# A change to a kernel

A Trainium2 kernel in raw Bass. Each change is traced through the code before it is run; then its result is given, and at the end why.

## The inputs

From the reference program:

~~~python
D_MODEL = 1024
BATCH = 1
SEQ = 256
DEPTH = 1
CONV_A_WIDTH = 512
CONV_A_K = 3
DN_HEADS = 8
DN_DK = 128
DN_DV = 128
DN_CONV_K = 5
CHUNK = 64
DN_QK = DN_HEADS * DN_DK
DN_VW = DN_HEADS * DN_DV
N_BRANCH = 2
D_FF = 2816
N_MOD = 9
EPS = 1e-6
SPLIT_SIZES = (
    CONV_A_WIDTH,
    CONV_A_WIDTH,
    CONV_A_WIDTH,
    2 * DN_QK + DN_VW,
    DN_VW,
    4 * DN_HEADS,
    N_BRANCH * D_MODEL,
)
IN_COLS = sum(SPLIT_SIZES)
SPLIT_OFFSETS = tuple(int(v) for v in np.cumsum(SPLIT_SIZES)[:-1])
DEPTH_2 = 2
N_META = 16
RMS_EPS = 1e-6
D_FF_2 = 4 * D_MODEL
N_EVEN = (DEPTH_2 + 1) // 2
N_ODD = DEPTH_2 // 2
RWKV_HEAD = 64
RWKV_WIDTH = D_MODEL // 2
RWKV_HEADS = RWKV_WIDTH // RWKV_HEAD
DECAY_RANK = 64
ICLR_RANK = 64
GATE_RANK = 128
GN_EPS = RWKV_HEAD * 1e-5
POOL_WIDTH = D_MODEL - RWKV_WIDTH
POOL_WINDOWS = (2, 4, 8, 16)
POOL_GROUPS = len(POOL_WINDOWS)
POOL_GROUP_W = POOL_WIDTH // POOL_GROUPS
EVEN_IN = SHIFT_WIDTH + POOL_WIDTH
DIFF_HEADS = 8
SUBLN_EPS = 1e-5
def setup_inputs(seed=0):
    out = dict(first_inputs(seed))
    for name, value in second_inputs(seed + 1).items():
        if name != "x":
            out[name + "_2"] = value
    return out
def setup_inputs(seed=0):
    import zlib
    import numpy as np
    out = dict(_drawn_inputs(seed))
    spreads = {}
    factors = {'norm_ffn1': 4.367,
     'dn_norm': 35.334,
     'norm_ffn2': 29.41,
     'ev_w_up_2': 2.985,
     'ev_a0_2': 3.246,
     'ev_k_k_2': 102.653,
     'ev_ln_b_2': 3.651,
     'norm_mix': 3.01}
    for name, (base, spread) in spreads.items():
        noise = np.random.default_rng([zlib.crc32(name.encode()), seed]).standard_normal(out[name].shape)
        drawn = base * np.exp(spread * noise) if base else spread * noise
        out[name] = __import__('jax').numpy.asarray(drawn.astype(out[name].dtype))
    for name, factor in factors.items():
        out[name] = (out[name] * factor).astype(out[name].dtype)
    return out
~~~

## The kernel

This version passes the check below. Parts that the changes do not touch are left out, as marked.

~~~python
from contextlib import ExitStack
import numpy as np
import concourse.bass as bass
from concourse import mybir
F32 = mybir.dt.float32
F32R = mybir.dt.float32r
ALU = mybir.AluOpType
ACT = mybir.ActivationFunctionType
AX = mybir.AxisListType
P = 128
D = 1024
DT = D // P
T1 = 256
META = 16
T2 = T1 + META
# ... lines 16 to 19 left out
HEADS = 8
SLAB_K = 8
SLAB_N = 256
# ... lines 23 to 32 left out
RW = 4
# ... lines 34 to 36 left out
def each_pair(eng, pairs, unroll, body, peeled=0):
# ... lines 38 to 49 left out
    def __init__(self, name, pairs, kts, pick, rs=1, taker="dve", ada0=None, flat=False):
        self.name, self.pairs, self.kts, self.pick, self.rs = name, pairs, kts, pick, rs
        self.g = len(kts)
        self.ada0, self.flat = ada0, flat
        self.taker, self.r0, self.s0, self.o0, self.t0, self.other = taker, 0, 0, 0, 0, None
# ... lines 55 to 59 left out
        self.taken = {"act": 0, "dve": 0}
    def add(self, sec, between=()):
        sec.r0, sec.s0, sec.o0 = len(self.raw), self.s, self.o
        sec.t0 = self.taken[sec.taker]
# ... lines 64 to 102 left out
        return tiles_of(arrays[name][0])[:, :, order[n] * SLAB_N:(order[n] + 1) * SLAB_N]
    return pick
# ... lines 105 to 111 stand in the diff
ADA_SLABS, UPFRONT, BESIDE_UP, BESIDE_CA = 36, 8, FF1T, 2
ADA_IN_MIX = (UPFRONT + BESIDE_UP) // 2
# ... lines 114 to 123 left out
    S = {}
    def add(name, pairs, pick, kts=K8, between=(), **kw):
        S[name] = plan.add(Section(name, pairs, kts, pick, **kw), between)
# ... lines 127 to 184 left out
def constants():
# ... lines 186 to 198 left out
    place, cols, at0 = {}, [], 0
# ... lines 200 to 214 left out
def build(nc, t, plan, S, const_cols, place):
    with ExitStack() as ctx:
        def sb(name, shape, dt=F32, c=ctx):
            return c.enter_context(nc.sbuf_tensor(name, shape, dt))
# ... lines 219 to 243 left out
        x_hi = sb("x_hi", [P, DT, T2], F32R)
# ... lines 245 to 259 left out
        banks = [ctx.enter_context(nc.psum_tensor(f"bank{i}", [P, 512], F32)) for i in range(8)]
        def const(name, rows=P):
            a, b = place[name]
            return cst[0:rows, a:b]
# ... lines 264 to 270 left out
        def col(name, i, n=1):
            v, row = vcol[name]
            return vec[:, v, row + i:row + i + n]
# ... lines 274 to 277 left out
        act_took = sem("act_took")
# ... lines 279 to 284 left out
        def link(eng, who, ins):
            steps[who] += 1
            ins.then_inc(step[who], 1)
            eng.wait_ge(step[who], steps[who])
# ... lines 289 to 296 left out
        def load(sp, r, r_at, sec, g):
            cols = sec.kts[g] * SLAB_N
# ... lines 299 to 328 left out
        def following(sec, i, U, u, g, last):
            if g + 1 < sec.g:
                return sec, g + 1, numbers(sec, i, U, u, g + 1)
            if not last:
                return sec, 0, numbers(sec, i, U, u + 1, 0)
            k = order.index(sec) + 1
            return (order[k], 0, numbers(order[k], None, 0, 0, 0)) if k < len(order) else None
# ... lines 336 to 343 left out
        def split_lo(dve, nxt):
            if nxt is None:
                return
            sec, g, (r, r_at, s, s_at, landed) = nxt
            kt = sec.kts[g]
            dve.wait_ge(hi_done, s + 1)
            nc.vector.tensor_tensor(w_lo[:, s_at % 2, 0:kt], raw[:, r_at % RING, 0:kt],
                                    w_hi[:, s_at % 2, 0:kt].bitcast(F32), ALU.subtract).then_inc(raw_used, 1)
# ... lines 352 to 358 left out
        def act_pairs(act, sec, take, peeled=1, ahead=False, whole=True):
            U = unroll_of(sec)
            def body(i, u, last):
                for g in range(sec.g):
                    if not (ahead and i is None and u == 0 and g == 0):
                        split_hi(act, following(sec, i, U, u, g, last))
                    if g == 0 and (i is not None or u):
                        take(i, u - 1, U)
            each_pair(act, sec.pairs, U, body, peeled=peeled)
            if whole:
                take(None, sec.pairs - 1, U)
# ... lines 370 to 384 left out
        def out_bank(sec, u, j):
            return banks[2 * ((sec.o0 + u) % 2) + j]
        def keep_busy(stationary, moving, times, bank=7):
            for _ in range(times):
                nc.tensor.matmul(banks[bank][:, 0:moving.shape[-1]], stationary, moving, start=True, stop=True)
        def pe_pairs(pe, sec, xh, xl, L, after=None, norm=None, tile_ready=None, U=2, busy=0, begun=(), by_tiles=False, busy_bank=7, lead=None, phases=None):
# ... lines 391 to 437 left out
        def taken(eng, sec, i, u, U):
            eng.wait_ge(took[sec.taker], at(i, U, sec.t0 + u + 3))
        def outputs_ready(eng, sec, i, u, U):
            s = at(i, U * sec.g, sec.s0 + (u + 1) * sec.g - 1)
            eng.wait_ge(slab_done, s + 3)
# ... lines 443 to 447 left out
        def dve_ada(dve, blk, b, half, r, r_at, landed, k0=0, k1=KA, odd=stat_odd):
# ... lines 449 to 496 left out
        class Norm:
# ... lines 498 to 507 left out
            def square(self, act, u, sq):
                nc.scalar.activation(sq[:, 2 * u:2 * u + 2], self.src[:, 2 * u:2 * u + 2], ACT.Square).then_inc(n_sq, 1)
# ... lines 510 to 521 left out
            def fold(self, dve, u, sq):
# ... lines 523 to 527 left out
                pair = sq[:, 2 * u - 2:2 * u]
# ... lines 529 to 668 left out
        class Inverse:
# ... lines 670 to 698 left out
            def product(self, bank, col0, left, right):
                half = self.W // 2
                for k in range(self.nh):
                    for rows in self.quads:
                        mm = nc.tensor.matmul(bank[rows, col0 + k * half:col0 + (k + 1) * half], left(rows, k), right(rows, k), start=True, stop=True)
# ... lines 704 to 711 stand in the diff
                for c in range(2):
                    pe.wait_ge(self.on.p_done, self.at0["p"] + self.nth(l, c))
                    if l and not self.turned(l):
                        self.product(self.y_banks[c], 256, lambda rows, k: self.y[rows, c, k, 0:self.W], self.part(self.prod, l, c, self.source))
                    self.product(self.y_banks[c], 0, lambda rows, k: self.prod[rows, c, k, 0:self.W], self.part(self.y, l, c, self.target)).then_inc(self.on.yu_ready, 1)
            def cross_p(self, pe):
                e, o = self.cross_rows()
                for c in range(2):
                    pe.wait_ge(self.on.y_done, self.at0["y"] + self.nth(self.levels, c))
# ... lines 721 to 723 left out
            def cross_y(self, pe):
                e, o = self.cross_rows()
                for c in range(2):
                    pe.wait_ge(self.on.p_done, self.at0["p"] + self.nth(self.levels, c))
                    for k in range(self.nh):
                        mm = nc.tensor.matmul(self.y_banks[c][e, k * QUAD:(k + 1) * QUAD], self.prod[o, c, k], self.y[o, c, k], start=True, stop=True)
                    mm.then_inc(self.on.yu_ready, 1)
# ... lines 731 to 766 left out
            def begin(self, dve):
# ... lines 768 to 779 left out
                for c in range(2):
                    y = self.y[rows, c, :, 0:self.W]
                    for r in self.quads:
                        mask = masks[r, 0, self.target, 0:half][:, None, :, None].broadcast_to([self.W, self.nh, half, 1])
# ... lines 784 to 791 left out
            def begin_chunk(self, dve, c):
# ... lines 793 to 796 left out
                for r in self.quads:
                    mask = masks[r, 0, self.target, 0:half][:, None, :, None].broadcast_to([self.W, self.nh, half, 1])
# ... lines 799 to 805 left out
            def masked(self, dve, l):
                half, a0, rows, b = self.W // 2, self.at0, slice(0, self.C), 1 << l
                masks = const("levels").rearrange("p (l f n) -> p l f n", l=LEVELS, f=2)
                mask = masks[rows, l, self.flip, 0:half].rearrange("p (n b) -> p n b", b=b)[:, None].broadcast_to([self.C, self.nh, half // b, b])
# ... lines 810 to 813 left out
            def grow(self, dve, l):
                a0, rows, b = self.at0, slice(0, self.C), 1 << l
                for c in range(2):
                    x, y = self.x[rows, c, :, 0:self.W], self.y[rows, c, :, 0:self.W]
                    part = joined(x, l, self.source)
# ... lines 819 to 824 left out
                    part = joined(y, l, self.target)
# ... lines 826 to 836 left out
        class Quarters:
# ... lines 838 to 845 left out
            def on_pe(self, pe, upto):
                for m in range(self.done["pe"], upto):
                    p, j, k0 = m // 4, m // 2 % 2, 4 * (m % 2)
# ... lines 849 to 897 left out
        def swiglu(ups, down, gate, norm, then, first=False):
# ... lines 899 to 903 left out
            with ExitStack() as c:
# ... lines 905 to 913 left out
                with nc.Block() as block:
# ... lines 915 to 920 left out
                    def _(act):
# ... lines 922 to 935 left out
                        def square(i, u, U):
                            taken(act, down, None, u, 0)
                            then.square(act, u, sq)
# ... lines 939 to 1016 left out
        def heads4(bank):
            return bank[:].rearrange("p (h n) -> p h n", h=4)
# ... lines 1019 to 1037 left out
        small = sem("mix_small")
# ... lines 1039 to 1117 left out
                def rows_out(n):
                    act.wait_ge(rows_ready, n + 1)
                    act.wait_ge(end_exp if n in KEYS else kr_done, 1)
                    rows = banks[4 + n % 2][:].rearrange("p (c h n) -> p c h n", c=2, h=2)
                    for c in range(2):
                        for hh in range(2):
                            head = 2 * (n % 4) + hh
                            if n in KEYS:
                                ins = nc.scalar.activation(k_end[:, c, head], rows[:, c, hh], ACT.Copy, scale=g_end[:, c, c, head:head + 1])
                            else:
                                ins = nc.scalar.activation(v_rows[:, c, head], rows[:, c, hh], ACT.Copy, scale=k_root[:, 4, c, head:head + 1])
                    ins.then_inc(rows_taken, 1)
# ... lines 1130 to 1327 left out
        STEP_BANKS = {0: ((6, 7),) * 6, 1: ((6, 7), (2, 3), (6, 7), (4, 5), (2, 3), (6, 7))}
# ... lines 1329 to 1563 left out
                def outputs(d, c, n):
                    for half in range(2):
                        dve.wait_ge(o_ready, 4 * d + 2 * (c != d) + half + 1)
                        o = o_sum[:, 4 * half:4 * half + 4, c * P:(c + 1) * P]
                        bank = heads4(banks[STEP_BANKS[d][n][half]])
                        if d == 0:
                            nc.vector.tensor_copy(o, bank).then_inc(o_done, 1)
                        else:
                            nc.vector.tensor_tensor(o, o, bank, ALU.add).then_inc(o_done, 1)
# ... lines 1573 to 1648 left out
        with nc.Block() as block:
# ... lines 1650 to 1656 left out
            def _(act):
                def square(n):
                    if n >= 2:
                        act.wait_ge(on_sum, n - 1)
                    nc.scalar.activation(osq[:, 2 * (n % 2):2 * (n % 2) + 2], o_sum[:, 2 * n:2 * n + 2], ACT.Square)
                    nc.scalar.activation(qsq[:, 2 * (n % 2):2 * (n % 2) + 2], q_t[:, 2 * n:2 * n + 2], ACT.Square, scale=0.128).then_inc(on_sq, 1)
# ... lines 1663 to 1798 left out
        class BothNorms(Norm):
# ... lines 1800 to 1803 left out
            def square(self, act, u, sq):
                if u == 0:
                    nc.scalar.activation(self.sq_meta[:], h[:, :, 0:META], ACT.Square).then_inc(self.n_sq2, 1)
                nc.scalar.activation(sq[:, 2 * u:2 * u + 2], h1[:, 2 * u:2 * u + 2], ACT.Square).then_inc(n_sq, 1)
                for k in (2 * u, 2 * u + 1):
                    ins = nc.scalar.activation(self.sq_both[:, k], h1[:, k], ACT.Square, scale=col("norm_final", k))
                ins.then_inc(self.n_sq2, 1)
# ... lines 1811 to 1852 left out
                nc.vector.scalar_tensor_tensor(out=stat[:, 0], in0=banks[5][:, 0:T2], scalar=1.0 / D, in1=stat[:, 2], op0=ALU.mult, op1=ALU.mult).then_inc(q["ms2"], 1)
# ... lines 1854 to 1876 left out
        r_t, k_t, v_t = ys[:, 0:4], ys[:, 4:8], ys[:, 8:12]
        pool_u = ys[:, 14:18]
        nb_t = sb("nb_t", [P, RW, T2], c=rw)
        gate_t = sb("gate_t", [P, RW, T2], c=rw)
# ... lines 1881 to 1885 left out
        pre = ExitStack()
        mid_e = sb("mid_e", [P, DT, T2], c=pre)
        w_up = sb("w_up", [P, 512], c=pre)
        g_up = sb("g_up", [P, 512], c=pre)
# ... lines 1890 to 1898 stand in the diff
            @block.sync
            def _(sp):
# ... lines 1901 to 1904 left out
            def _(act):
# ... lines 1906 to 1910 left out
                def take(i, n, U):
# ... lines 1912 to 1931 left out
                    if n == 5:
# ... lines 1933 to 1937 left out
                        act.wait_ge(q["ex_done"], 1)
                        nc.scalar.activation(log_g[:], log_g[:], ACT.Exp, scale=-DECAY).then_inc(q["ex_done"], 1)
                        nc.scalar.activation(log_w[:], log_w[:], ACT.Exp, scale=-DECAY).then_inc(q["ex_done"], 1)
                def take_u(i, n, U):
                    copy(S["ev_u"], n, SHIFTED + 2 * n)
                    if n == 0:
                        for c in range(3):
                            act.wait_ge(q["vr_mm"], c + 1)
                            C = min(P, T2 - c * P)
                            nc.scalar.activation(v_rw[0:C, c], banks[4 + c][0:C], ACT.Copy).then_inc(q["vr_out"], 1)
# ... lines 1948 to 1954 stand in the diff
                norm_in.on_dve(dve, mid_e)
                def shifted(i, n, U):
                    b, k0 = n % 2, 2 * EV_ORDER[n]
                    taken(dve, S["ev_s"], None, n, 0)
# ... lines 1959 to 1981 left out
                        nc.vector.tensor_tensor(log_w[:], log_g[:], log_w[:], ALU.subtract).then_inc(q["ex"], 1)
# ... lines 1983 to 1998 left out
                dve.wait_ge(q["kk_y"], 1)
# ... lines 2000 to 2004 left out
                link(dve, "dve", nc.vector.tensor_tensor(kk_t[:], kk_t[:], e3[:], ALU.mult))
                link(dve, "dve", nc.vector.scalar_tensor_tensor(out=nb_t[:], in0=kk_t[:], scalar=-1.0, in1=nb_t[:], op0=ALU.mult, op1=ALU.mult))
                dve.wait_ge(q["ex_done"], 3)
                nc.vector.tensor_tensor(kk_t[:], kk_t[:], log_w[:], ALU.mult)
# ... lines 2009 to 2015 stand in the diff
                    for k in range(RW):
                        ks, out = slice(k * P, (k + 1) * P), banks[4 + k][:, 0:T2]
# ... lines 2018 to 2028 left out
                        if n == 5:
                            pe.wait_ge(q["g_out"], k + 1)
                            pe.wait_ge(q["kk_sq"], 1)
                            nc.tensor.matmul(out, const("halves"), e1[:, k], start=True, stop=True).then_inc(q["kk_sum"], 1)
                def beside_u(i, n, U):
                    if n == 0:
                        pe.wait_ge(q["kk_ms"], 1)
                        pe.wait_ge(q["sh_done"], VAL2 + 1)
                        for c in range(3):
                            C = min(P, T2 - c * P)
# ... lines 2039 to 2065 stand in the diff
        rhs_r, w_r = acc[:, 0], acc[:, 1]
        cat = stat[:]
        free_w = 1 - S["ev_out"].s0 % 2
        over_x = nc.alloc_sbuf_tensor_at("over_x", [P, 2, DT, T2], F32, offset=x_at)
        over_hi, over_lo = (nc.alloc_sbuf_tensor_at(f"over_w{n}", [P, SLAB], F32, offset=w_at + (2 * n + free_w) * SLAB * 4) for n in range(2))
        diff, sum_a, sum_b = over_x[:, 0, 0:4], over_x[:, 1, 0:4], over_x[:, 1, 4:8]
        dev = over_hi[:, 0:2 * 512].rearrange("p (c n) -> p c n", c=2)
# ... lines 2073 to 2079 stand in the diff
        heads8 = lambda x: x.rearrange("p (h n) -> p h n", h=HEADS)
        grams = [(nb_t, kk_t), (k_t, kk_t), (nb_t, r_t), (k_t, r_t)]
        LATER = [(1, 0), (2, 0), (3, 0), (1, 1), (2, 1), (3, 1)]
        LATER_BANKS = [(2, 3)] + [(6, 7)] * 5
        whole_tail = Chain("tail")
        big = Inverse(rb_at, rinv_x, rinv_y, rprod, rb_at, 2 * RW, P, 0, Chain("rwkv"))
        small = Inverse(rb_at2, rinv_x2, rinv_y2, rprod2, rinv_t2, RW, TAIL, 0, whole_tail, (6, 7), (6, 7))
# ... lines 2087 to 2089 left out
        def chunk_cols(c):
            return slice(c * P, min(T2, (c + 1) * P))
        def halves_of(c):
            return slice(c * P, c * P + 64), slice(c * P + 64, c * P + P)
        with nc.Block() as block:
            @block.sync
            def _(sp):
# ... lines 2097 to 2114 stand in the diff
                        pe.wait_ge(m["kb_out"], 2)
                    for n, x in enumerate((nb_t, k_t)):
# ... lines 2117 to 2124 stand in the diff
                    for k in range(RW):
                        mm = nc.tensor.transpose(banks[(4, 6)[c]][:, k * P:(k + 1) * P], dev[:, c, k * P:(k + 1) * P], ident)
# ... lines 2127 to 2141 left out
                    nc.tensor.matmul(banks[7][:, 64 * n:64 * (n + 1)], const("halves"), x, start=True, stop=True).then_inc(m["e_sum"], 1)
                def step_of(c):
                    C, cols = min(P, T2 - c * P), chunk_cols(c)
                    has_state, makes_state = c > 0, c < 2
# ... lines 2146 to 2150 left out
                    if has_state:
                        pe.wait_ge(m["st_out"], c)
                        pe.wait_ge(m["hat2"], 2)
                    for k in range(RW):
                        if has_state:
                            nc.tensor.matmul(banks[0][0:C, k * P:(k + 1) * P], kk_t[:, k, cols], state_bd[:, k], start=True, stop=False, skip_group_check=True)
                        for par in range(2):
                            mm = nc.tensor.matmul(of(banks[0], k, par), head(ak, k, par), of(v_rw[:, c], k, par), start=not has_state, stop=True, skip_group_check=True)
                    mm.then_inc(m["rr"], 1)
# ... lines 2160 to 2165 stand in the diff
                        begin_out(BEGUN[4:6])
                        small.wait_whole(pe)
                    pe.wait_ge(m["rr_out"], c + 1)
                    for k in range(RW):
# ... lines 2170 to 2177 stand in the diff
                    if makes_state:
                        pe.wait_ge(m["kb_out"], 2 * c + 2)
# ... lines 2180 to 2183 left out
                        mm.then_inc(m["st"], 1)
# ... lines 2185 to 2202 left out
                    mm.then_inc(m["oo"], 1)
                    if makes_state:
                        small.products_y(pe, 2 * c + 1)
# ... lines 2206 to 2248 stand in the diff
                begin_out(BEGUN[0:4])
                step_of(2)
                normed_tiles(0)
                pe.wait_ge(m["oo_out"], 3)
# ... lines 2253 to 2267 left out
            def _(act):
                def square(c):
                    C = min(P, T2 - c * P)
                    act.wait_ge(m["d2"], c + 1)
                    if c:
                        act.wait_ge(m["ms"], c)
                    nc.scalar.activation(dev2[0:C], dev[0:C, c], ACT.Square).then_inc(m["d2_sq"], 1)
                def root(c):
                    C = min(P, T2 - c * P)
                    act.wait_ge(m["ms"], c + 1)
                    nc.scalar.activation(gn[0:C, 3, c], gn[0:C, 2, c], ACT.Abs_reciprocal_sqrt).then_inc(m["y"], 1)
                def rows_out(c):
                    for n in range(2):
                        act.wait_ge(m["kb_mm"], 2 * c + n + 1)
                        nc.scalar.activation(rows_kb[c][:, n], banks[2 + n][:], ACT.Copy).then_inc(m["kb_out"], 1)
                def outputs(c):
                    C = min(P, T2 - c * P)
                    act.wait_ge(m["oo"], c + 1)
                    nc.scalar.activation(o_rows[0:C, c], banks[5][0:C], ACT.Copy).then_inc(m["oo_out"], 1)
                def high(c):
                    act.wait_ge(m["o_done"], c + 1)
                    nc.scalar.activation(x_hi[:, 0:4, chunk_cols(c)], cat[:, :, chunk_cols(c)], ACT.Copy).then_inc(m["o_hi"], 1)
                def pool_out(k0):
# ... lines 2291 to 2310 stand in the diff
                square(1)
                root(1)
                act.wait_ge(m["oo"], 3)
                nc.scalar.activation(end_o, banks[5][:, 0:64], ACT.Copy).then_inc(m["oo_out"], 1)
# ... lines 2315 to 2318 left out
                nc.scalar.activation(x_hi[:, 0:4, end_cols], cat[:, :, end_cols], ACT.Copy).then_inc(m["e_hi"], 1)
                high(1)
            @block.vector
            def _(dve):
                def later(l):
                    x, c = LATER[l]
                    pair = LATER_BANKS[l]
                    dst, mask = ((ak_t, "before"), (rb_t, "upto"), (rk_t, "upto"))[x - 1]
                    for par in range(2):
                        dve.wait_ge(m["gr"], 4 + 2 * l + par + 1)
                        nc.vector.tensor_tensor(dst[:, par, RW * c:RW * c + RW], heads4(banks[pair[par]]),
                                                const(mask)[:, None, :].broadcast_to([P, RW, P]), ALU.mult).then_inc(m["gr_out"], 1)
                def rescaled(c):
                    c0, c1 = halves_of(c)
                    f_a, f_b = (g_fin[:, :, 2 * c + x:2 * c + x + 1] for x in range(2))
                    fa, fb = f_a.broadcast_to([P, RW, 64]), f_b.broadcast_to([P, RW, 64])
                    if c:
                        for x in (kk_t[:], r_t):
                            nc.vector.tensor_tensor(x[:, :, c1], x[:, :, c1], fa, ALU.mult)
                    nc.vector.tensor_tensor(w_end[:, c], f_a, f_b, ALU.mult)
                    for n, x in enumerate((nb_t[:], k_t)):
# ... lines 2340 to 2350 stand in the diff
                        nc.vector.tensor_copy(sum_a[:, 2:4, 0:4], sum_b[:, 2:4, 0:4])
                        link(dve, "dve", nc.vector.tensor_tensor(sum_a[:, 2:4, 4:T2], sum_b[:, 2:4, 4:T2], sum_b[:, 2:4, 0:T2 - 4], ALU.add))
                        nc.vector.tensor_copy(sum_b[:, 3:4, 0:8], sum_a[:, 3:4, 0:8])
                        link(dve, "dve", nc.vector.tensor_tensor(sum_b[:, 3:4, 8:T2], sum_a[:, 3:4, 8:T2], sum_a[:, 3:4, 0:T2 - 8], ALU.add))
                    if part == 2:
                        dve.wait_ge(m["pw"], 16)
                        counts = pool_wc[:, 4 * P:].rearrange("p (g n) -> p g n", g=4)
                        sums = (sum_a, sum_b, sum_a, sum_b)
                        for k, win in enumerate(WINDOWS):
                            nc.vector.tensor_tensor(head16[:, k], sums[k][:, k, 0:16], counts[:, k], ALU.mult)
                            ins = nc.vector.scalar_tensor_tensor(out=diff[:, k], in0=sums[k][:, k], scalar=1.0 / win, in1=u[:, k], op0=ALU.mult, op1=ALU.subtract)
# ... lines 2362 to 2370 stand in the diff
                    dve.wait_ge(m["bd0"], 1)
                    for par in range(2):
                        ps = slice(64 * par, 64 * par + 64)
# ... lines 2374 to 2381 left out
                def solved(c):
                    C = min(P, T2 - c * P)
                    dve.wait_ge(m["ww"], c + 1)
                    nc.vector.tensor_copy(w_r[0:C], banks[1][0:C]).then_inc(m["ww_out"], 1)
                def right_side(c):
                    C = min(P, T2 - c * P)
                    dve.wait_ge(m["rr"], c + 1)
                    nc.vector.tensor_copy(rhs_r[0:C], banks[0][0:C]).then_inc(m["rr_out"], 1)
                def centred(c):
                    C = min(P, T2 - c * P)
# ... lines 2392 to 2396 left out
                def variance(c):
                    C = min(P, T2 - c * P)
                    dve.wait_ge(m["d2_sq"], c + 1)
                    link(dve, "dve", nc.vector.reduce_sum(gn[0:C, 1, c], heads8(dev2[0:C]), AX.X))
                    nc.vector.tensor_scalar(gn[0:C, 2, c], gn[0:C, 1, c], 1.0 / 64, GN_EPS, ALU.mult, ALU.add).then_inc(m["ms"], 1)
                def normed(c):
                    C = min(P, T2 - c * P)
                    inverse_root(dve, m["y"], c + 1, gn[0:C, 2, c], gn[0:C, 3, c], gn[0:C, 4, c], gn[0:C, 5, c])
                    rstd = gn[0:C, 5, c][:, :, None].broadcast_to([C, HEADS, 64])
                    nc.vector.tensor_tensor(heads8(dev[0:C, c]), heads8(dev[0:C, c]), rstd, ALU.mult).then_inc(m["nrm"], 1)
                for n, x in enumerate((nb_t[:], k_t)):
# ... lines 2408 to 2446 stand in the diff
                for c in range(2):
                    right_side(c)
                    small_p(2 * c)
# ... lines 2450 to 2460 stand in the diff
                    small.grow(dve, 2 * c + 1)
# ... lines 2462 to 2468 left out
                dve.wait_ge(m["g_w"], 1)
# ... lines 2470 to 2477 left out
                at0 = scaled(0)
# ... lines 2479 to 2499 left out
        def plain(sec, xh, xl, dst, before=None, norm=None, then=None, L=T2, store=None, begun=()):
# ... lines 2501 to 2557 left out
        def mlp(up, down, layer, before, make_then, hs, L, store=None):
            whole = ExitStack()
            out = sb(f"down_out{layer}", [P, DT, L], c=whole)
            squares = sb(f"late_sq{layer}", [P, DT, L], c=whole)
            rr = sb(f"late_rr{layer}", [P, L], c=whole)
            norm = Norm(out, L, g_row(layer, 3), add_to=hs, folded=True)
            then = make_then()
            with ExitStack() as c:
# ... lines 2566 to 2572 left out
                with nc.Block() as block:
# ... lines 2574 to 2579 left out
                    def _(act):
# ... lines 2581 to 2598 left out
                        def square(i, u, U):
                            taken(act, down, None, u, 0)
                            norm.square(act, u, squares)
# ... lines 2602 to 2680 left out
        GROUPS, UNITS, STREAMED = 4, 2 * HEADS, 12
# ... lines 2682 to 3045 left out
    plan, S = make_plan()
# ... lines 3047 to 3069 left out
~~~

## The check

Each version is built for the chip and then run in the instruction-level simulator with its race detector on. The run must end, and the outputs must be finite and agree with the reference within bounds. A version can fail by a data race, a semaphore race, a deadlock, NaN or inf, wrong values, a read of memory that it has not written, or a refusal by the build. The simulator fills memory that was never written with NaN and refuses most reads of bytes that still belong to an earlier tile. The race detector takes semaphore waits and drains, with what follows from them, as order. Queue order serves between TensorE's matmuls and transposes, except in the row-tile case below; on another engine it does not order a compute instruction's write after an earlier compute instruction's read, whatever the distance. It also counts as data races, when nothing orders them, two engines on one PSUM bank and 32-partition quadrant, reads included; two matmuls from different row tiles of one tiling mode into one bank and quadrant; and two Pool instructions in which different Q7 cores both read or both write the same 16 partitions, the cores being counted from each operand's start partition. A wait on an engine's compute instruction covers its earlier compute instructions. Most reads of SBUF or PSUM bytes last written under another tensor's name are refused, padding included.

## Change 1, to the kernel above

~~~diff
--- before.py
+++ after.py
@@ -105,7 +105,7 @@
 EV_ORDER = (6, 2, 3, 0, 1, 4, 5)
 NEEDED = P
 GAP_BUSY, LATE_BUSY, FIRST_BUSY, TAIL_BUSY = 40, 32, 20, 8
-TURN_BUSY, FIRST_TURN_BUSY, HATS_BUSY, SOLVE_BUSY, STEP_BUSY, END_BUSY, OUT_BUSY, MIX_BUSY = 3, 12, 4, 3, 8, 24, 14, 26
+TURN_BUSY, FIRST_TURN_BUSY, SOLVE_BUSY, END_BUSY, OUT_BUSY, MIX_BUSY = 4, 12, 3, 24, 14, 26
 UP_BUSY, RECURRENT_BUSY = 28, 50
 X_BEFORE = 112
 OPEN_BUSY = (2, 5, 9, 7, 3)
@@ -704,8 +704,8 @@
                 return mm
             def part(self, x, l, c, side):
                 return lambda rows, k: joined(x[rows, c, k:k + 1, 0:self.W], l, side)[:, 0]
-            def products_p(self, pe, l):
-                for c in range(2):
+            def products_p(self, pe, l, chunks=(0, 1)):
+                for c in chunks:
                     pe.wait_ge(self.on.y_done, self.at0["y"] + self.nth(l, c))
                     self.product(self.p_banks[c], 0, lambda rows, k: self.a_t[rows, c, k, rows], self.part(self.x, l, c, self.source)).then_inc(self.on.p_ready, 1)
             def products_y(self, pe, l):
@@ -1890,9 +1890,12 @@
         low = sb("low", [P, 2, T2], c=pre)
         first_r, second_r, both_r = (sb(n, [P, w], c=pre) for n, w in (("first_r", T2), ("second_r", T2), ("both_r", T1)))
         shift = sb("shift", [P, 2, 2, T2], c=pre)
-        log_w, log_g, reset, e1, e2, e3, bonus = (sb(n, [P, RW, T2], c=pre) for n in ("log_w", "log_g", "reset", "e1", "e2", "e3", "bonus"))
+        log_w, reset, e1, e2, e3 = (sb(n, [P, RW, T2], c=pre) for n in ("log_w", "reset", "e1", "e2", "e3"))
+        sb("pre_end", [P, 192], c=pre)
+        bonus_at = nc.sbuf_base
+        bonus, log_g = (sb(n, [P, RW, T2], c=pre) for n in ("bonus", "log_g"))
         names = ("ev_small", "y_zero", "sh_sub", "sh_done", "lo_act", "lo_mm", "lo_out", "a_mm", "a_out", "g_mm", "g_out",
-                 "kk_sq", "kk_sum", "kk_ms", "kk_y", "kk_ok", "bon", "bon_mm", "vr_mm", "vr_out", "ex", "ex_done", "reset_ok", "ms2", "y2")
+                 "kk_sq", "kk_sum", "kk_ms", "kk_y", "kk_ok", "bon", "vr_mm", "vr_out", "ex", "ex_done", "reset_ok", "ms2", "y2")
         q = {n: sem(n) for n in names}
         LOW, KEY2, REC2, VAL2 = 0, 2, 4, 6
         with nc.Block() as block:
@@ -1948,7 +1951,7 @@
                 norm_in.on_act(act, mid_e, lambda: split_hi_ahead(act, S["ev_s"]))
                 act.wait_ge(q["y_zero"], 1)
                 act_pairs(act, S["ev_s"], take, ahead=True)
-                act_pairs(act, S["ev_u"], take_u)
+                act_pairs(act, S["ev_u"], take_u, whole=False)
             @block.vector
             def _(dve):
                 flat = lambda x: x[:].rearrange("p a b -> p (a b)")
@@ -2009,7 +2012,6 @@
                 nc.vector.tensor_tensor(nb_t[:], nb_t[:], reset[:], ALU.mult)
                 dve.wait_ge(q["bon"], 1)
                 nc.vector.tensor_tensor(k_t, k_t, reset[:], ALU.mult)
-                nc.vector.tensor_tensor(r_t, r_t, log_g[:], ALU.mult)
             @block.tensor
             def _(pe):
                 def beside(i, n, U):
@@ -2039,27 +2041,21 @@
                             for k in range(RW):
                                 mm = nc.tensor.transpose(banks[4 + c][0:C, k * P:(k + 1) * P], v_t[:, k, c * P:c * P + C], ident)
                             mm.then_inc(q["vr_mm"], 1)
-                    else:
-                        pe.wait_ge(q["bon"], 1)
-                        for k in range(RW):
-                            if k < 3:
-                                pe.wait_ge(q["vr_out"], k + 1)
-                            nc.tensor.matmul(banks[4 + k][:, 0:T2], const("halves"), bonus[:, k], start=True, stop=True).then_inc(q["bon_mm"], 1)
                 pe_pairs(pe, S["ev_s"], x_hi, x_lo, T2, beside, norm_in, U=7, busy=RECURRENT_BUSY)
                 pe_pairs(pe, S["ev_u"], x_hi, x_lo, T2, beside_u)
-                pe.wait_ge(act_took, 2 + S["ev_u"].t0 + 1)
-                keep_busy(x_hi[:, 0, 0:P], x_hi[:, 1, 0:T1], HATS_BUSY, 2 * (S["ev_u"].o0 % 2))
         pre.close()
         ch = ExitStack()
         rb_at, ak_t, rb_t, rk_t = (sb(n, [P, 2, 2 * RW, P], c=ch) for n in ("rb_at", "ak_t", "rb_t", "rk_t"))
         rinv_x, rinv_y, rprod = (sb(n, [P, 2, 2 * RW, QUAD], c=ch) for n in ("rinv_x", "rinv_y", "rprod"))
+        assert nc.sbuf_base <= bonus_at
+        rows_kb = [sb(f"rows_kb{c}", [P, 2, 512], c=ch) for c in range(2)]
+        gn = sb("gn", [P, 6, 3, HEADS], c=ch)
+        assert bonus_at + 2 * RW * T2 * 4 <= nc.sbuf_base
         TAIL = T2 - 2 * P
         rb_at2, ak_t2, rb_t2, rk_t2, rinv_x2, rinv_y2, rprod2, rinv_t2 = (
             sb(n, [TAIL, 2, RW, TAIL], c=ch) for n in ("rb_at2", "ak_t2", "rb_t2", "rk_t2", "rinv_x2", "rinv_y2", "rprod2", "rinv_t2"))
         hats = [sb(f"hats{c}", [P, 2, RW, 64], c=ch) for c in range(2)]
-        rows_kb = [sb(f"rows_kb{c}", [P, 2, 512], c=ch) for c in range(2)]
         w_end = sb("w_end", [P, 2, RW, 1], c=ch)
-        gn = sb("gn", [P, 6, 3, HEADS], c=ch)
         head16 = sb("head16", [P, 4, 16], c=ch)
         pool_wc = sb("pool_w", [P, 4 * P + 64], c=ch)
         pool_w = pool_wc[:, 0:4 * P].rearrange("p (g d) -> p g d", g=4)
@@ -2073,7 +2069,7 @@
         end_o, end_dev, end_sq, end_ms, end_y, end_tmp, end_root, end_out = (over_hi[:, 2 * 512 + 64 * n:2 * 512 + 64 * (n + 1)] for n in range(8))
         dev2 = over_hi[:, 3 * 512:4 * 512]
         z_pool = over_lo[:, 0:4 * T2].rearrange("p (k n) -> p k n", k=4)
-        names = ("hat", "bonus", "gr", "gr2", "gr2_out", "gr_act", "gr_out", "hat2", "kb_mm", "kb_out", "rr", "rr_out", "ww", "ww_out", "oo", "oo_out", "st", "st_out", "bd0",
+        names = ("hat", "decayed", "bon_mm", "bon_v", "pairs", "gr", "gr2", "gr2_out", "gr_act", "gr_out", "hat2", "kb_mm", "kb_out", "rr", "rr_out", "ww", "ww_out", "oo", "oo_out", "st", "st_out", "bd0",
                  "pw", "d2", "d2_sq", "ms", "y", "nrm", "tr", "o_done", "pl", "pl_mm", "z_done", "z_hi", "z_lo", "o_hi", "v_b", "g_w",
                  "e_sum", "e_sq", "e_ms", "e_y", "e_done", "e_hi")
         m = {n: sem("c_" + n) for n in names}
@@ -2097,18 +2093,35 @@
                 sp.dma_start(pool_wc[:], t["pool_w"]).then_inc(m["pw"], 16)
             @block.tensor
             def _(pe):
+                def gram_wide(x, c, par, bank):
+                    left, right = grams[x]
+                    ps, cols = slice(64 * par, 64 * par + 64), chunk_cols(c)
+                    for k in range(RW):
+                        nc.tensor.matmul(banks[bank][:, k * P:(k + 1) * P], left[ps, k, cols], right[ps, k, cols], start=True, stop=True)
+                def gram_corner(x, c, par, bank):
+                    ps, (_, c1) = slice(64 * par, 64 * par + 64), halves_of(c)
+                    for k in range(RW):
+                        mm = nc.tensor.matmul(banks[bank][0:64, k * P + 64:(k + 1) * P], hats[c][ps, x % 2, k], grams[x][1][ps, k, c1], start=True, stop=True)
+                    mm.then_inc(m["gr"], 1)
                 def gram(x, c, pair):
-                    left, right = grams[x]
-                    cols, (_, c1) = chunk_cols(c), halves_of(c)
                     for par in range(2):
-                        ps = slice(64 * par, 64 * par + 64)
-                        for k in range(RW):
-                            nc.tensor.matmul(banks[pair[par]][:, k * P:(k + 1) * P], left[ps, k, cols], right[ps, k, cols], start=True, stop=True)
+                        gram_wide(x, c, par, pair[par])
                     for par in range(2):
-                        ps = slice(64 * par, 64 * par + 64)
-                        for k in range(RW):
-                            mm = nc.tensor.matmul(banks[pair[par]][0:64, k * P + 64:(k + 1) * P], hats[c][ps, x % 2, k], right[ps, k, c1], start=True, stop=True)
-                        mm.then_inc(m["gr"], 1)
+                        gram_corner(x, c, par, pair[par])
+                def bonus_product(k):
+                    if k >= 2:
+                        pe.wait_ge(m["bon_v"], k - 1)
+                    nc.tensor.matmul(banks[2 + k % 2][:, 0:T2], const("halves"), bonus[:, k], start=True, stop=True).then_inc(m["bon_mm"], 1)
+                def ends_of(xs):
+                    cols2 = chunk_cols(2)
+                    for x in xs:
+                        left, right = grams[x]
+                        for par in range(2):
+                            ps = slice(64 * par, 64 * par + 64)
+                            for k in range(RW):
+                                at0 = (x * RW + k) * TAIL
+                                mm = nc.tensor.matmul(banks[2 + par][0:TAIL, at0:at0 + TAIL], left[ps, k, cols2], right[ps, k, cols2], start=True, stop=True)
+                    mm.then_inc(m["gr2"], 1)
                 def rows_of_keys(c):
                     pe.wait_ge(m["hat2"], c + 1)
                     if c:
@@ -2117,8 +2130,8 @@
                         for k in range(RW):
                             mm = nc.tensor.transpose(banks[2 + n][:, k * P:(k + 1) * P], x[:, k, chunk_cols(c)], ident)
                         mm.then_inc(m["kb_mm"], 1)
-                def pool_products(k0):
-                    for k in (k0, k0 + 1):
+                def pool_products(*tiles):
+                    for k in tiles:
                         nc.tensor.matmul(banks[POOL_BANKS[k]][:, 0:T2], pool_w[:, k], diff[:, k], start=True, stop=True).then_inc(m["pl_mm"], 1)
                 def normed_tiles(c):
                     pe.wait_ge(m["nrm"], c + 1)
@@ -2160,6 +2173,7 @@
                     if makes_state:
                         if c == 0:
                             pe.wait_ge(m["z_done"], 2)
+                            pe.wait_ge(m["gr2_out"], 2)
                         small.products_p(pe, 2 * c)
                         idle_slab(1, SOLVE_BUSY)
                     else:
@@ -2170,8 +2184,11 @@
                         for par in range(2):
                             mm = nc.tensor.matmul(of(banks[1], k, par), head(inv_c, k, par), of(rhs_r, k, par), start=True, stop=True)
                     mm.then_inc(m["ww"], 1)
-                    if makes_state:
-                        idle_slab(4, STEP_BUSY)
+                    if c == 0:
+                        rows_of_keys(1)
+                    elif c == 1:
+                        pe.wait_ge(m["kb_out"], 4)
+                        pool_products(2, 3)
                     else:
                         begin_out(BEGUN[6:8])
                     pe.wait_ge(m["ww_out"], c + 1)
@@ -2206,43 +2223,44 @@
                 def idle_slab(bank, times):
                     s = S["ev_out"].s0 % 2
                     keep_busy(w_hi[:, s, 0, 0:P], w_hi[:, s, 1], times, bank)
-                cols2 = chunk_cols(2)
-                for x, (left, right) in enumerate(grams):
-                    for par in range(2):
-                        ps = slice(64 * par, 64 * par + 64)
-                        for k in range(RW):
-                            at0 = (x * RW + k) * TAIL
-                            mm = nc.tensor.matmul(banks[par][0:TAIL, at0:at0 + TAIL], left[ps, k, cols2], right[ps, k, cols2], start=True, stop=True)
-                mm.then_inc(m["gr2"], 1)
-                pe.wait_ge(m["hat"], 1)
-                gram(0, 0, (2, 3))
-                pe.wait_ge(m["hat"], 2)
-                pe.wait_ge(m["bonus"], 1)
-                gram(0, 1, (6, 7))
+                for par in range(2):
+                    for c in range(2):
+                        gram_wide(0, c, par, (2, 6)[c] + par)
+                    for c in range(2):
+                        pe.wait_ge(m["hat"], c + 1)
+                        gram_corner(0, c, par, (2, 6)[c] + par)
                 for l in range(LEVELS):
                     if l == 0:
-                        pe.wait_ge(m["gr2_out"], 2)
-                        pe.wait_ge(m["gr_act"], 2)
+                        pe.wait_ge(m["gr_act"], 3)
                         pe.wait_ge(m["hat"], 4)
+                    elif l == 1:
+                        pe.wait_ge(act_took, 2 + S["ev_u"].t0 + 2)
+                        big.products_p(pe, l, (0,))
+                        idle_slab(1, TURN_BUSY)
+                        big.products_p(pe, l, (1,))
+                        pe.wait_ge(m["decayed"], 1)
+                        pe.wait_ge(m["gr_act"], 4)
+                        pe.wait_ge(m["gr_out"], 2)
                     else:
-                        idle_slab(0, TURN_BUSY)
+                        bonus_product(l - 2)
                         big.products_p(pe, l)
-                        pe.wait_ge(m["gr_act"], 4)
                         pe.wait_ge(m["gr_out"], 2 * l)
                     gram(*LATER[l], LATER_BANKS[l])
                     if l == 5:
+                        pe.wait_ge(m["bon_v"], 4)
                         rows_of_keys(0)
                     if l:
                         big.products_y(pe, l)
                 big.cross_p(pe)
-                rows_of_keys(1)
-                big.cross_y(pe)
                 pe.wait_ge(m["pw"], 16)
                 pe.wait_ge(m["pl"], 1)
                 pe.wait_ge(m["gr_out"], 12)
                 pool_products(0)
-                pe.wait_ge(m["kb_out"], 4)
-                pool_products(2)
+                pe.wait_ge(m["kb_out"], 2)
+                ends_of((0, 1))
+                big.cross_y(pe)
+                pool_products(1)
+                ends_of((2, 3))
                 big.wait_whole(pe)
                 step_of(0)
                 step_of(1)
@@ -2291,20 +2309,24 @@
                     for k in (k0, k0 + 1):
                         act.wait_ge(m["pl_mm"], k + 1)
                         nc.scalar.activation(z_pool[:, k], banks[POOL_BANKS[k]][:, 0:T2], ACT.Identity, scale=col("ev_pool_scale_2", k)).then_inc(m["z_done"], 1)
-                for c in range(2):
-                    for par in range(2):
-                        act.wait_ge(m["gr"], 2 * c + par + 1)
-                        nc.scalar.activation(rb_at[:, par, RW * c:RW * c + RW], heads4(banks[((2, 3), (6, 7))[c][par]]), ACT.Copy, scale=-1.0).then_inc(m["gr_act"], 1)
+                outputs_ready(act, S["ev_u"], None, 1, 0)
+                for j in range(2):
+                    ins = nc.scalar.activation(pool_u[:, 2 + j], out_bank(S["ev_u"], 1, j)[:, 0:T2], ACT.Copy)
+                ins.then_inc(act_took, 1)
+                for par in range(2):
+                    for c in range(2):
+                        act.wait_ge(m["gr"], 2 * par + c + 1)
+                        nc.scalar.activation(rb_at[:, par, RW * c:RW * c + RW], heads4(banks[(2, 6)[c] + par]), ACT.Copy, scale=-1.0).then_inc(m["gr_act"], 1)
                 rows_out(0)
                 big.diagonal(act)
-                rows_out(1)
                 big.corner(act)
                 pool_out(0)
+                rows_out(1)
+                outputs(0)
+                square(0)
                 pool_out(2)
                 act.wait_ge(m["z_done"], 4)
                 nc.scalar.activation(x_hi[:, 4:8], z_pool, ACT.Copy).then_inc(m["z_hi"], 1)
-                outputs(0)
-                square(0)
                 root(0)
                 outputs(1)
                 small.diagonal(act)
@@ -2340,11 +2362,17 @@
                         nc.vector.tensor_tensor(x[:, :, c0], hats[c][:, n], fb, ALU.mult)
                         ins = nc.vector.tensor_tensor(x[:, :, c1], x[:, :, c1], fb, ALU.mult)
                     ins.then_inc(m["hat2"], 1)
+                def bonus_values(k):
+                    dve.wait_ge(m["bon_mm"], k + 1)
+                    nc.vector.tensor_tensor(v_t[:, k], v_t[:, k], banks[2 + k % 2][:, 0:T2], ALU.mult).then_inc(m["bon_v"], 1)
+                def pairs_of_tokens():
+                    taken(dve, S["ev_u"], None, 1, 0)
+                    nc.vector.tensor_copy(sum_a[:, :, 0:1], pool_u[:, :, 0:1])
+                    nc.vector.tensor_tensor(sum_a[:, :, 1:T2], pool_u[:, :, 1:T2], pool_u[:, :, 0:T2 - 1], ALU.add).then_inc(m["pairs"], 1)
                 def windows(part):
                     u = pool_u
                     if part == 0:
-                        nc.vector.tensor_copy(sum_a[:, :, 0:1], u[:, :, 0:1])
-                        link(dve, "dve", nc.vector.tensor_tensor(sum_a[:, :, 1:T2], u[:, :, 1:T2], u[:, :, 0:T2 - 1], ALU.add))
+                        dve.wait_ge(m["pairs"], 1)
                         nc.vector.tensor_copy(sum_b[:, 1:4, 0:2], sum_a[:, 1:4, 0:2])
                         link(dve, "dve", nc.vector.tensor_tensor(sum_b[:, 1:4, 2:T2], sum_a[:, 1:4, 2:T2], sum_a[:, 1:4, 0:T2 - 2], ALU.add))
                     if part == 1:
@@ -2362,9 +2390,15 @@
                         link(dve, "dve", ins)
                         nc.vector.tensor_tensor(diff[:, :, 0:16], head16[:], u[:, :, 0:16], ALU.subtract).then_inc(m["pl"], 1)
                     if part == 3:
+                        dve.wait_ge(m["bon_v"], 4)
                         for k in range(RW):
                             ins = nc.vector.scalar_tensor_tensor(out=v_t[:, k], in0=v_t[:, k], scalar=col("ev_ln_b_2", k), in1=gate_t[:, k], op0=ALU.add, op1=ALU.mult)
                         ins.then_inc(m["v_b"], 1)
+                    if part == 4:
+                        dve.wait_ge(m["v_b"], 1)
+                        for k in range(RW):
+                            ins = nc.vector.tensor_scalar(gate_t[:, k], gate_t[:, k], col("ev_ln_w_2", k), None, ALU.mult)
+                        ins.then_inc(m["g_w"], 1)
                 def new_state(c):
                     dve.wait_ge(m["st"], c + 1)
                     dve.wait_ge(m["oo"], c + 1)
@@ -2408,39 +2442,33 @@
                     for c in range(2):
                         f_a = g_fin[:, :, 2 * c:2 * c + 1].broadcast_to([P, RW, 64])
                         nc.vector.tensor_tensor(hats[c][:, n], x[:, :, halves_of(c)[0]], f_a, ALU.mult).then_inc(m["hat"], 1)
-                for k in range(RW):
-                    ins = nc.vector.tensor_tensor(v_t[:, k], v_t[:, k], banks[4 + k][:, 0:T2], ALU.mult)
-                ins.then_inc(m["bonus"], 1)
-                small.begin(dve)
-                dve.wait_ge(m["gr2"], 1)
-                for par in range(2):
-                    tails = [banks[par][0:TAIL, x * RW * TAIL:(x + 1) * RW * TAIL].rearrange("p (k n) -> p k n", k=RW) for x in range(4)]
-                    for x, (dst, mask) in enumerate(((ak_t2, "before"), (rb_t2, "upto"), (rk_t2, "upto")), 1):
-                        nc.vector.tensor_tensor(dst[:, par], tails[x], const(mask)[0:TAIL, 0:TAIL][:, None, :].broadcast_to([TAIL, RW, TAIL]), ALU.mult)
-                    nc.vector.tensor_scalar(rb_at2[:, par], tails[0], -1.0, None, ALU.mult).then_inc(m["gr2_out"], 1)
+                nc.vector.tensor_tensor(r_t, r_t, log_g[:], ALU.mult).then_inc(m["decayed"], 1)
                 for c in range(2):
-                    dve.wait_ge(m["gr_act"], c + 3)
+                    dve.wait_ge(m["gr_act"], 2 * c + 2)
                     big.begin_chunk(dve, c)
                 for l in range(LEVELS):
                     if l:
                         big.masked(dve, l)
+                    if l >= 2:
+                        bonus_values(l - 2)
                     later(l)
-                    if l == 5:
-                        rescaled(1)
-                    if l:
+                    if l == 0:
+                        pairs_of_tokens()
+                    else:
                         big.grow(dve, l)
-                    if l < 3:
-                        windows(l)
-                    if l == 3:
-                        split_lo(dve, following(S["ev_u"], None, 2, 1, 0, True))
+                    if l and l < 4:
+                        windows(l - 1)
                     if l == 4:
                         rescaled(0)
                 big.crossed(dve)
-                windows(3)
-                dve.wait_ge(m["v_b"], 1)
-                for k in range(RW):
-                    ins = nc.vector.tensor_scalar(gate_t[:, k], gate_t[:, k], col("ev_ln_w_2", k), None, ALU.mult)
-                ins.then_inc(m["g_w"], 1)
+                rescaled(1)
+                small.begin(dve)
+                dve.wait_ge(m["gr2"], 2)
+                for par in range(2):
+                    tails = [banks[2 + par][0:TAIL, x * RW * TAIL:(x + 1) * RW * TAIL].rearrange("p (k n) -> p k n", k=RW) for x in range(4)]
+                    for x, (dst, mask) in enumerate(((ak_t2, "before"), (rb_t2, "upto"), (rk_t2, "upto")), 1):
+                        nc.vector.tensor_tensor(dst[:, par], tails[x], const(mask)[0:TAIL, 0:TAIL][:, None, :].broadcast_to([TAIL, RW, TAIL]), ALU.mult)
+                    nc.vector.tensor_scalar(rb_at2[:, par], tails[0], -1.0, None, ALU.mult).then_inc(m["gr2_out"], 1)
                 def small_p(l):
                     small.zero(dve, nc.vector, l)
                     small.masked(dve, l)
@@ -2450,11 +2478,15 @@
                     if c:
                         centred(0)
                     solved(c)
+                    if c == 0:
+                        windows(3)
                     small.grow(dve, 2 * c)
                     small_p(2 * c + 1)
-                    if c:
+                    if c == 0:
+                        windows(4)
+                        split_lo(dve, following(S["ev_u"], None, 2, 1, 0, True))
+                    else:
                         variance(0)
-                    else:
                         dve.wait_ge(m["z_hi"], 1)
                         nc.vector.tensor_tensor(x_lo[:, 4:8], z_pool, x_hi[:, 4:8].bitcast(F32), ALU.subtract).then_inc(m["z_lo"], 1)
                     new_state(c)
~~~

### Trace

1. Hunks in order.
- Busy constants change.
- `products_p` gains `chunks`.
- The `pre` tensors are reordered with a 192-word `pre_end`, then `bonus`, `log_g`. `bon_mm` leaves `q`.
- `ev_u` runs with `whole=False`.
- The `r_t *= log_g` product, the bonus matmuls and a keep-busy leave the first block.
- `rows_kb` and `gn` move up under two asserts.
- Gram, bonus and tail-gram helpers appear. `pool_products` takes tiles.
- `step_of` gains `gr2_out`, `rows_of_keys(1)` and `pool_products(2, 3)`.
- The PE main loop, the ACT list and the DVE list are reordered around `gr`, `gr_act`, `bon_mm`, `bon_v`, `decayed`, `pairs`, `gr2`.

2. The asserts, in bytes from the common base. `pre`: mid_e 8704, w_up and g_up 4096, low 2176, first/second/both 3200, shift 4352, five `[P,4,272]` at 4352 = 21760, `pre_end` 768. The sum is 45056 = `bonus_at`. `ch`: four of 8192 = 32768. QUAD follows from `product`: eight heads of `half` columns end where column 256 starts, so half is 32 and W is 64; `prod[o, c, k]` yields 64 rows, so QUAD is 64. Three of 4096 = 12288. The sum is 45056, so the first assert holds with equality. Then rows_kb 8192 and gn 576 give 53824, against 45056 + 8704 = 53760. The second holds by 64 bytes.

3. Do live `bonus` and `log_g` get overwritten? Only `rows_kb` and `gn` cover them. `rows_kb[0]` is written after `kb_mm` 1, which follows all four bonus products on PE; PE instructions complete in order. `log_g` is read by the DVE product that raises `decayed`, which PE waits for at l = 1, before any `kb_mm`. `gn` comes later still, behind waits on PE results. Both were fully written before the block ended, under these names.

4. The untaken last pair of `ev_u`. `take_u` for n = 0 runs in the old block and takes pair 0 and the `vr` banks 4 to 6. Pair 1 is read by ACT in the new block: `outputs_ready(..., 1, 0)`, copies into `pool_u[:, 2 + j]`, one `act_took`. The count becomes t0 + 4; PE waits `2 + t0 + 2`, DVE's `taken` waits t0 + 1 + 3. They match. Which banks hold pair 1? `2*((o0+1)%2)+j`, with `o0` set by left-out section lines. PE guards only the first use of banks 0 and 1 with this wait, which fits odd `o0`; were it even, gram 0 would overwrite banks 2 and 3. No printed line shows an even value. This remains a residual risk.

5. First grams. The order is par 0: c 0, c 1 into banks 2, 6; par 1: banks 3, 7. Row tile 0 uses 2 and 6, row tile 64 uses 3 and 7, so no bank sees two row tiles. `gr` reads 1 for (par 0, c 0), 2 for (0, 1), 3 for (1, 0), 4 for (1, 1), and ACT waits `2 * par + c + 1`. The corners need nb hats, `hat` 1 and 2, which is the DVE loop order.

6. Does `begin_chunk(c)` with `gr_act >= 2*c+2` read unwritten data? `rb_at` is indexed [par, RW*c+k], and Inverse indexes `a_t[rows, c, k, rows]`, so its c is par. Par 0 is complete at 2, par 1 at 4. The old 3 and 4 match the old chunk-major order in the same way. Closed.

7. Later grams. At l = 0 banks 2, 3 need `gr_act` 1 and 3; PE waits 3. At l = 1 banks 6, 7 need 4, which is waited, with `decayed` before `r_t` enters. At l = 2, `gr_out` 4 covers banks 6, 7. `bonus_product(0)` in bank 2 needs `later(0)` finished: `gr_out` 2 was waited at l = 1. k = 2 reuses bank 2 after `bon_v` 1, k = 3 bank 3 after `bon_v` 2. `rows_of_keys(0)` waits `bon_v` 4. DVE supplies `bonus_values(3)` at l = 5 before `later(5)`, needing only `bon_mm` 4, which is already issued. No cycle.

8. Windows. `sum_a` lies over x bytes whose PE readers ended in the former block. `pairs` orders the first sums. Parts 0, 1, 2 run at l = 1, 2, 3, so `pl` arrives before PE's wait. Part 3 waits `bon_v` 4 and part 4 waits `v_b`, covering the `gate_t` read then write.

9. `rescaled(1)` now follows `crossed`. Chunk-1 grams are complete through `later(5)`. The tail grams read columns 256 to 271, while rescaling touches 128 to 255. `hat2` 2 is raised before PE needs it in step 0.

10. Tail grams. `ends_of` writes 16 rows of banks 2 + par after `kb_out` 2; columns run to 256. `gr2` reaches 2 and DVE waits 2. The next user of banks 2, 3 is `rows_of_keys(1)`, behind PE's wait for `gr2_out` 2. `small.products_p(0)` also follows that wait. DVE's `small.begin` again precedes the gr2 wait; its body is left out.

11. Deadlock over steps 0 and 1. PE step 0 waits `z_done` 2: ACT `pool_out(0)` needs `pl_mm` 1, 2, both issued before `wait_whole`. ACT `rows_out(1)` needs `kb_mm` 4, issued after `ww` 1; DVE answers `ww` independently. Then `outputs(0)`, and `square(0)` waits for `centred(0)` in DVE's c = 1 trip. That trip needs `rr` 2, which needs `st_out` 1 from `new_state(0)`, and `oo` 1: both available. PE step 1 waits `kb_out` 4, already given, and issues pool tiles 2, 3; ACT raises `z_hi`. DVE waits for `z_hi` after `variance(0)`, whose `d2_sq` came from `square(0)`. `root(0)` follows. No cycle.

12. Pool banks: `POOL_BANKS` is left out; the old `kb_out` 4 wait fits 2, 3 for the last tiles, and `z_done` 2 before small fits 6, 7. `x_lo[:, 4:8]` is now filled at c = 1, before `new_state(1)`. `begin_out` is left out; the `z_lo` semaphore exists for its reader. `split_lo` precedes `new_state(0)`, hence PE's step 1.

13. Space. `ch` keeps its total and exceeds `pre`, which grew by 768 bytes, so the peak is unchanged.

14. Weighing. Every printed count matches. The riskiest new access is the early gram write of banks 2, 3 while `ev_u` pair 1 is untaken, safe if pair 1 is in banks 0, 1, whose first use the `act_took` wait guards. Next is `rows_kb` over `bonus` and `log_g`, closed by `bon_v` 4 and `decayed`. The forecast is a pass.

Verdict before the run: it passes the check (chance of passing: 82 in 100).

### Result

The version passed the check. It also gave the right result on a Trainium2 chip.

## Why change 1 passed

A near version read memory that it had not written, or went out of bounds:

~~~text
RuntimeError: Attempt to read data for sbuf tensor late_log_g_10221 (id: 121) accessed memory that's potentially conflicting with
  - log_g (line 218, 
~~~

From that version to this one:

~~~diff
--- before.py
+++ after.py
@@ -2051,6 +2051,4 @@
         rows_kb = [sb(f"rows_kb{c}", [P, 2, 512], c=ch) for c in range(2)]
         gn = sb("gn", [P, 6, 3, HEADS], c=ch)
-        late_bonus = nc.alloc_sbuf_tensor_at("late_bonus", [P, RW, T2], F32, offset=bonus_at)
-        late_log_g = nc.alloc_sbuf_tensor_at("late_log_g", [P, RW, T2], F32, offset=bonus_at + RW * T2 * 4)
         assert bonus_at + 2 * RW * T2 * 4 <= nc.sbuf_base
         TAIL = T2 - 2 * P
@@ -2114,5 +2112,5 @@
                     if k >= 2:
                         pe.wait_ge(m["bon_v"], k - 1)
-                    nc.tensor.matmul(banks[2 + k % 2][:, 0:T2], const("halves"), late_bonus[:, k], start=True, stop=True).then_inc(m["bon_mm"], 1)
+                    nc.tensor.matmul(banks[2 + k % 2][:, 0:T2], const("halves"), bonus[:, k], start=True, stop=True).then_inc(m["bon_mm"], 1)
                 def ends_of(xs):
                     cols2 = chunk_cols(2)
@@ -2445,5 +2443,5 @@
                         f_a = g_fin[:, :, 2 * c:2 * c + 1].broadcast_to([P, RW, 64])
                         nc.vector.tensor_tensor(hats[c][:, n], x[:, :, halves_of(c)[0]], f_a, ALU.mult).then_inc(m["hat"], 1)
-                nc.vector.tensor_tensor(r_t, r_t, late_log_g[:], ALU.mult).then_inc(m["decayed"], 1)
+                nc.vector.tensor_tensor(r_t, r_t, log_g[:], ALU.mult).then_inc(m["decayed"], 1)
                 for c in range(2):
                     dve.wait_ge(m["gr_act"], 2 * c + 2)
~~~

The place most likely to break is `bonus` and `log_g` being read after `pre.close()`, while the `ch` tensors are laid over the same region. Three things keep it right.

First, placement. `assert nc.sbuf_base <= bonus_at` holds with equality at 45056 bytes, so only `rows_kb` and `gn` cover the pair (8704 bytes under 8768).

Second, order. PE takes its last `bonus` read before `rows_of_keys(0)`, whose `kb_mm` increments gate ACT's write of `rows_kb[0]`. The `log_g` product raises `decayed`, which PE waits for at `l == 1`, ahead of any `kb_mm`. The first `gn` writes come later, in the step phase.

Third, the names. The matmul reads `bonus[:, k]` and the product reads `log_g[:]`, the names under which the bytes were written.

The near version had the same layout and waits, but read through `late_bonus` and `late_log_g`, made by `alloc_sbuf_tensor_at` at the same addresses. Its message refuses the read of `late_log_g` as conflicting with `log_g`. The deciding rule comes from the check: most reads of SBUF or PSUM bytes last written under another tensor's name are refused, and this read was. That refusal concerns naming; no chip run of the near version is shown.

The trace in hindsight. The forecast was right. Step 3 decided it: the overlay is covered only by `rows_kb` and `gn`, the last reads precede those writes, and the bytes were written "under these names". Step 2 recounts to 45056, 53824 and 53760 as stated. Step 4 rested on left-out lines for `o0`, and step 12 on guesses for `POOL_BANKS` and `begin_out`; step 10 left the body of `small.begin` unread. The pass settles these for the checker, and the separate chip run gave the right result.

To carry over. When a change reads a tensor after its scope is closed and its bytes are handed to new tensors, check which new tensors cover them, that every late read is ordered before their first write, and that the read uses the name under which the bytes were written.
